# Building the gate-scaled one-hot tiles of the expert gate matrix on the vector engine in experts_in

A Trainium2 kernel in raw Bass, reviewed for correctness before it was run.

## The reference

~~~python
import math
import jax, jax.numpy as jnp
from jax import lax
import numpy as np
D_MODEL = 1024
BATCH = 1
SEQ = 1024
DEPTH = 1
RET_HEADS = 4
RET_HEAD_DIM = 128
RET_WIDTH = RET_HEADS * RET_HEAD_DIM
RET_CHUNK = 128
SWA_Q_HEADS = 8
SWA_KV_HEADS = 2
SWA_HEAD_DIM = 64
SWA_WIDTH = SWA_Q_HEADS * SWA_HEAD_DIM
SWA_KV_WIDTH = SWA_KV_HEADS * SWA_HEAD_DIM
WINDOW = 128
MIX_WIDTH = RET_WIDTH + SWA_WIDTH
IN_COLS = 4 * RET_WIDTH + SWA_WIDTH + 2 * SWA_KV_WIDTH
ROPE_THETA = 10000.0
PEER_HEADS = 8
PEER_N_KEYS = 128
PEER_N_EXPERTS = PEER_N_KEYS * PEER_N_KEYS
PEER_QUERY_DIM = 256
PEER_HALF = PEER_QUERY_DIM // 2
PEER_TOPK = 16
PEER_TOKEN_BLOCK = 128
LN_EPS = 1e-5
GN_EPS = 1e-6
ALPHA = (2.0 * DEPTH) ** 0.25
BETA = (8.0 * DEPTH) ** -0.25
NEG_INF = -1e30
kernel_name = "hymba_retnet_swa_peer_deepnorm"
def layer_norm(x, w, b):
    xf = x.astype(jnp.float32)
    mu = jnp.mean(xf, axis=-1, keepdims=True)
    var = jnp.mean(jnp.square(xf - mu), axis=-1, keepdims=True)
    return ((xf - mu) * lax.rsqrt(var + LN_EPS) * w.astype(jnp.float32) + b.astype(jnp.float32)).astype(x.dtype)
def head_group_norm(y):
    yf = y.astype(jnp.float32)
    mu = jnp.mean(yf, axis=-1, keepdims=True)
    var = jnp.mean(jnp.square(yf - mu), axis=-1, keepdims=True)
    return ((yf - mu) * lax.rsqrt(var + GN_EPS)).astype(y.dtype)
def rotary(x, pos):
    d = x.shape[-1]
    inv = 1.0 / (ROPE_THETA ** (jnp.arange(0, d, 2, dtype=jnp.float32) / d))
    ang = pos.astype(jnp.float32)[:, None] * inv[None, :]
    cos = jnp.cos(ang)[None, :, None, :]
    sin = jnp.sin(ang)[None, :, None, :]
    xf = x.astype(jnp.float32)
    x1, x2 = xf[..., : d // 2], xf[..., d // 2:]
    out = jnp.concatenate([x1 * cos - x2 * sin, x2 * cos + x1 * sin], axis=-1)
    return out.astype(x.dtype)
def retention(q, k, v):
    B, S, H, d = q.shape
    C = RET_CHUNK
    n = S // C
    dt = q.dtype
    log_g = jnp.log(1.0 - 2.0 ** (-5.0 - jnp.arange(H, dtype=jnp.float32)))
    k = k * (d ** -0.5)
    qc = q.reshape(B, n, C, H, d).transpose(0, 3, 1, 2, 4)
    kc = k.reshape(B, n, C, H, d).transpose(0, 3, 1, 2, 4)
    vc = v.reshape(B, n, C, H, d).transpose(0, 3, 1, 2, 4)
    idx = jnp.arange(C, dtype=jnp.float32)
    diff = idx[:, None] - idx[None, :]
    decay = jnp.where(diff[None] >= 0,
                      jnp.exp(jnp.maximum(diff, 0.0)[None] * log_g[:, None, None]), 0.0).astype(dt)
    zeta = jnp.exp((C - 1.0 - idx)[None] * log_g[:, None]).astype(dt)
    xi = jnp.exp((idx + 1.0)[None] * log_g[:, None]).astype(dt)
    g_chunk = jnp.exp(C * log_g)
    scores = jnp.einsum('bhncd,bhnmd->bhncm', qc, kc) * decay[None, :, None]
    y_intra = jnp.einsum('bhncm,bhnme->bhnce', scores, vc)
    chunk_kv = jnp.einsum('bhnmd,bhnme->bhnde', kc * zeta[None, :, None, :, None], vc)
    kv_seq = jnp.moveaxis(chunk_kv, 2, 0)
    gc = g_chunk.astype(kv_seq.dtype)[None, :, None, None]
    def step(state, kv):
        return state * gc + kv, state
    _, prev = lax.scan(step, jnp.zeros_like(kv_seq[0]), kv_seq)
    prev = jnp.moveaxis(prev, 0, 2)
    y_cross = jnp.einsum('bhncd,bhnde->bhnce', qc * xi[None, :, None, :, None], prev)
    y = (y_intra + y_cross).transpose(0, 2, 3, 1, 4).reshape(B, S, H, d)
    return y
def sliding_window_attention(q, k, v, sinks):
    B, S, Hq, d = q.shape
    Hkv = k.shape[2]
    G = Hq // Hkv
    W = WINDOW
    n = S // W
    qb = q.reshape(B, n, W, Hkv, G, d)
    kb = k.reshape(B, n, W, Hkv, d)
    vb = v.reshape(B, n, W, Hkv, d)
    zk = jnp.zeros_like(kb[:, :1])
    kk = jnp.concatenate([jnp.concatenate([zk, kb[:, :-1]], axis=1), kb], axis=2)
    vv = jnp.concatenate([jnp.concatenate([zk, vb[:, :-1]], axis=1), vb], axis=2)
    s = jnp.einsum('bnqhgd,bnkhd->bnhgqk', qb, kk).astype(jnp.float32) * (d ** -0.5)
    qi = jnp.arange(W)[:, None] + W
    kj = jnp.arange(2 * W)[None, :]
    rel = qi - kj
    blk = jnp.arange(n)
    valid = ((rel >= 0) & (rel < W))[None] & ((blk[:, None, None] > 0) | (kj[None] >= W))
    s = jnp.where(valid[None, :, None, None], s, NEG_INF)
    sink = jnp.broadcast_to(sinks.astype(jnp.float32).reshape(Hkv, G)[None, None, :, :, None, None],
                            s.shape[:-1] + (1,))
    p = jax.nn.softmax(jnp.concatenate([s, sink], axis=-1), axis=-1)[..., :-1]
    o = jnp.einsum('bnhgqk,bnkhd->bnqhgd', p.astype(v.dtype), vv)
    return o.reshape(B, S, Hq, d)
def peer_ffn(x, w_pq, sub_keys, u_tab, v_tab):
    B, S, D = x.shape
    T = B * S
    H, K = PEER_HEADS, PEER_TOPK
    xt = x.reshape(T, D)
    q = (xt @ w_pq).reshape(T, H, 2, PEER_HALF)
    s = jnp.einsum('thpd,hpkd->thpk', q, sub_keys)
    s1, i1 = lax.top_k(s[:, :, 0], K)
    s2, i2 = lax.top_k(s[:, :, 1], K)
    cand = (s1[..., :, None] + s2[..., None, :]).reshape(T, H, K * K)
    cand_idx = (i1[..., :, None] * PEER_N_KEYS + i2[..., None, :]).reshape(T, H, K * K)
    top_s, pos = lax.top_k(cand, K)
    idx = jnp.take_along_axis(cand_idx, pos, axis=-1)
    g = jax.nn.softmax(top_s.astype(jnp.float32), axis=-1).astype(x.dtype)
    c = PEER_TOKEN_BLOCK
    nb = T // c
    def block(args):
        xb, ib, gb = args
        ib = ib.reshape(c, H * K)
        gb = gb.reshape(c, H * K)
        u = jnp.take(u_tab, ib, axis=0)
        a = jax.nn.gelu(jnp.einsum('cd,ced->ce', xb, u), approximate=False) * gb
        vsel = jnp.take(v_tab, ib, axis=0)
        return jnp.einsum('ce,ced->cd', a, vsel)
    y = lax.map(block, (xt.reshape(nb, c, D), idx.reshape(nb, c, H, K), g.reshape(nb, c, H, K)))
    return y.reshape(B, S, D)
def setup_inputs(seed: int = 0) -> dict:
    key = jax.random.key(seed)
    ks = jax.random.split(key, 13)
    f32 = jnp.float32
    col_scale = jnp.concatenate([
        jnp.ones((2 * RET_WIDTH,), f32),
        jnp.full((RET_WIDTH,), BETA, f32),
        jnp.ones((RET_WIDTH,), f32),
        jnp.ones((SWA_WIDTH + SWA_KV_WIDTH,), f32),
        jnp.full((SWA_KV_WIDTH,), BETA, f32),
    ])
    x = jax.random.normal(ks[0], (BATCH, SEQ, D_MODEL), f32)
    w_in = jax.random.normal(ks[1], (DEPTH, D_MODEL, IN_COLS), f32) * (D_MODEL ** -0.5) * col_scale
    ret_gn_w = 1.0 + 0.02 * jax.random.normal(ks[2], (DEPTH, RET_WIDTH), f32)
    swa_sinks = 0.5 * jax.random.normal(ks[3], (DEPTH, SWA_Q_HEADS), f32)
    w_out = jax.random.normal(ks[4], (DEPTH, MIX_WIDTH, D_MODEL), f32) * (MIX_WIDTH ** -0.5) * BETA
    ln1_w = 1.0 + 0.02 * jax.random.normal(ks[5], (DEPTH, D_MODEL), f32)
    ln1_b = 0.02 * jax.random.normal(ks[6], (DEPTH, D_MODEL), f32)
    w_pq = jax.random.normal(ks[7], (DEPTH, D_MODEL, PEER_HEADS * PEER_QUERY_DIM), f32) * (D_MODEL ** -0.5)
    peer_sub_keys = jax.random.normal(ks[8], (DEPTH, PEER_HEADS, 2, PEER_N_KEYS, PEER_HALF), f32) * (PEER_HALF ** -0.5)
    peer_u = jax.random.normal(ks[9], (DEPTH, PEER_N_EXPERTS, D_MODEL), f32) * (D_MODEL ** -0.5) * BETA
    peer_v = jax.random.normal(ks[10], (DEPTH, PEER_N_EXPERTS, D_MODEL), f32) * BETA
    ln2_w = 1.0 + 0.02 * jax.random.normal(ks[11], (DEPTH, D_MODEL), f32)
    ln2_b = 0.02 * jax.random.normal(ks[12], (DEPTH, D_MODEL), f32)
    return {"x": x, "w_in": w_in, "ret_gn_w": ret_gn_w, "swa_sinks": swa_sinks, "w_out": w_out,
            "ln1_w": ln1_w, "ln1_b": ln1_b, "w_pq": w_pq, "peer_sub_keys": peer_sub_keys,
            "peer_u": peer_u, "peer_v": peer_v, "ln2_w": ln2_w, "ln2_b": ln2_b}
def reference(x, w_in, ret_gn_w, swa_sinks, w_out, ln1_w, ln1_b, w_pq, peer_sub_keys,
              peer_u, peer_v, ln2_w, ln2_b):
    B, S, D = x.shape
    pos = jnp.arange(S)
    o1 = RET_WIDTH
    splits = [o1, 2 * o1, 3 * o1, 4 * o1, 4 * o1 + SWA_WIDTH, 4 * o1 + SWA_WIDTH + SWA_KV_WIDTH]
    h = x
    for l in range(DEPTH):
        proj = h @ w_in[l]
        rq, rk, rv, rg, sq, sk, sv = jnp.split(proj, splits, axis=-1)
        rq = rotary(rq.reshape(B, S, RET_HEADS, RET_HEAD_DIM), pos)
        rk = rotary(rk.reshape(B, S, RET_HEADS, RET_HEAD_DIM), pos)
        rv = rv.reshape(B, S, RET_HEADS, RET_HEAD_DIM)
        y_ret = head_group_norm(retention(rq, rk, rv)).reshape(B, S, RET_WIDTH) * ret_gn_w[l]
        y_ret = jax.nn.silu(rg) * y_ret
        sq = rotary(sq.reshape(B, S, SWA_Q_HEADS, SWA_HEAD_DIM), pos)
        sk = rotary(sk.reshape(B, S, SWA_KV_HEADS, SWA_HEAD_DIM), pos)
        sv = sv.reshape(B, S, SWA_KV_HEADS, SWA_HEAD_DIM)
        y_swa = sliding_window_attention(sq, sk, sv, swa_sinks[l]).reshape(B, S, SWA_WIDTH)
        mix = jnp.concatenate([y_ret, y_swa], axis=-1) @ w_out[l]
        h = layer_norm(ALPHA * h + mix, ln1_w[l], ln1_b[l])
        ffn = peer_ffn(h, w_pq[l], peer_sub_keys[l], peer_u[l], peer_v[l])
        h = layer_norm(ALPHA * h + ffn, ln2_w[l], ln2_b[l])
    return h
_drawn_inputs = setup_inputs
def setup_inputs(seed=0):
    import zlib
    import numpy as np
    out = dict(_drawn_inputs(seed))
    spreads = {}
    factors = {'ret_gn_w': 5.7, 'swa_sinks': 8.0, 'ln2_w': 2.829, 'ln2_b': 2.887}
    for name, (base, spread) in spreads.items():
        noise = np.random.default_rng([zlib.crc32(name.encode()), seed]).standard_normal(out[name].shape)
        drawn = base * np.exp(spread * noise) if base else spread * noise
        out[name] = __import__('jax').numpy.asarray(drawn.astype(out[name].dtype))
    for name, factor in factors.items():
        out[name] = (out[name] * factor).astype(out[name].dtype)
    return out
~~~

## The kernel before

This version passed the check below.

Parts that the change does not touch are left out, as marked.

~~~python
from contextlib import ExitStack
import numpy as np
import concourse.bass as bass
from concourse import mybir
F32 = mybir.dt.float32
F32R = mybir.dt.float32r
U32 = mybir.dt.uint32
ACT = mybir.ActivationFunctionType
ALU = mybir.AluOpType
AX = mybir.AxisListType
P = 128
D = 1024
T = 1024
KT = D // P
TB = T // P
RH, RD = 4, 128
RW = RH * RD
QH, KVH, SD = 8, 2, 64
G = QH // KVH
SW, SKV = QH * SD, KVH * SD
COLS = 4 * RW + SW + 2 * SKV
ALPHA = 2.0 ** 0.25
LN_EPS, GN_EPS = 1e-5, 1e-6
PH, NK, TOPK = 8, 128, 16
PAIRS = 2 * PH
NEG = -1e30
LOWEST = -3.0e38
GROUP = 4
GT = 32
NG = NK // GROUP
GB = 2
DB = TB - GB
DT = DB * P
def bc(ap, axis, n):
    v = ap.unsqueeze(axis)
    shape = list(v.shape)
# ... lines 37 to 58 left out
def memory(nc, ctx):
    def sb(name, shape, dt=F32):
        return ctx.enter_context(nc.sbuf_tensor(name, shape, dt))
    def bank(name):
        return ctx.enter_context(nc.psum_tensor(name, [P, 512], F32))
    def sem(name):
        return ctx.enter_context(nc.semaphore(name))
    return sb, bank, sem
def project(nc, d):
    chunks = [("rot", 0, 512), ("rot", 512, 512), ("copy", 1024, 512), ("silu", 1536, 512),
              ("rot64", 2048, 512), ("kv", 2560, 256)]
    NB = 4
    OUT = 3
    with ExitStack() as ctx:
# ... lines 73 to 99 left out
        with nc.Block() as block:
# ... lines 101 to 139 left out
            def _(act):
                def split_w(c, k):
                    w = chunks[c][2]
                    act.wait_ge(w_here[k], 16 * (c + 1))
                    if c >= 2:
                        act.wait_ge(tile_done, TB * (c - 1))
                    nc.scalar.activation(w_hi[:, c % 2, k, 0:w], w_raw[:, k, 0:w], ACT.Copy).then_inc(w_his, 1)
                for k in range(KT):
                    act.wait_ge(x_here[k], 16)
                    nc.scalar.activation(x_hi[:, k], x_raw[:, k], ACT.Copy).then_inc(x_his, 1)
                    split_w(0, k)
                for n, (c, tb) in enumerate(tiles):
# ... lines 152 to 206 left out
class Ahead:
    GATES_AHEAD = DT - P
# ... lines 209 to 232 left out
def attend(nc, d, hT_hi, hT_lo, room, spent):
    with ExitStack() as ctx:
# ... lines 235 to 265 left out
        RQ, RK, SQ, SK = b[3], b[4], b[5], b[0]
        RS, Y, KV = b[4], b[5], b[4]
        PV, YT, MIX, HT = b[0], b[1:3], b[6:8], b[6:8]
# ... lines 269 to 289 left out
        with nc.Block() as block:
# ... lines 291 to 435 left out
            def _(act):
                def split_wo(ks):
                    for k in ks:
                        act.wait_ge(wo_here[k % 4], 16 * (k // 4 + 1))
                        nc.scalar.activation(wo_hi[:, k], wo_raw[k % 4][:], ACT.Copy).then_inc(wo_his, 1)
                def turn(i):
                    front, back = parts(i)
                    if front:
                        act.wait_ge(qkT, 4 * i + 1)
                        nc.scalar.activation(rqT[:].rearrange("p h t -> p (h t)"), RQ[:], ACT.Copy).then_inc(q_evac_a, 1)
                        act.wait_ge(qkT, 4 * i + 3)
                        nc.scalar.activation(sqT[:].rearrange("p h t -> p (h t)"), SQ[:], ACT.Copy).then_inc(q_evac_a, 1)
                        if not back:
                            split_wo(range(4))
# ... lines 450 to 454 left out
                        for n in range(4):
                            act.wait_ge(pTs, 4 * i + n + 1)
                            nc.scalar.activation(pT[:, n * 2:n * 2 + 2].rearrange("p h a q -> p (h a q)"), b[n][:],
                                                 ACT.Copy).then_inc(pT_in, 1)
                        if not back:
                            split_wo(range(4, KT))
                    if back:
                        for n in range(2):
                            act.wait_ge(hTs, 2 * i - 1 + n)
                            nc.scalar.activation(hT_hi[:, 4 * n:4 * n + 4, bass.ds((i - 1) * P, P)],
                                                 HT[n][:].rearrange("p (k t) -> p k t", k=4), ACT.Copy).then_inc(hT_his, 1)
                    if front:
                        for n in range(2):
                            act.wait_ge(yTs, 2 * i + n + 1)
                            nc.scalar.activation(yT_hi[:, 4 * n:4 * n + 4].rearrange("p k t -> p (k t)"), YT[n][:],
                                                 ACT.Copy).then_inc(yT_his, 1)
                turns(act, TB + 1, turn)
            @block.gpsimd
            def _(pool):
# ... lines 474 to 478 left out
                def turn(i):
                    front, back = parts(i)
                    if front:
                        pool.wait_ge(qk_here, 32 * i + 32)
                        wait(pool, ret_kv, i)
                        nc.gpsimd.tensor_tensor(kz[:], pj[:, RW:2 * RW].rearrange("p (h c) -> p h c", h=RH),
                                                bc(zeta[:], 2, P), ALU.mult).then_inc(kz_in, 1)
                        pool.wait_ge(q_evac_a, 2 * i + 1)
                        nc.gpsimd.tensor_tensor(rqxT[:], rqT[:], xi[:], ALU.mult).then_inc(rqx_in, 1)
                        if not back:
                            pool.wait_ge(norm_here, 16)
                        pool.wait_ge(v_here, 32 * i + 32)
                        nc.gpsimd.tensor_tensor(pj[:, 3 * RW:4 * RW], pj[:, 3 * RW:4 * RW], gn_w[:],
                                                ALU.mult).then_inc(gate_in, 1)
                        if not back:
                            split_wo(range(4))
# ... lines 495 to 510 left out
            def _(v):
                chain = Chain(v, own)
                link = chain.link
                def turn(i):
                    front, back = parts(i)
                    if front:
# ... lines 517 to 522 left out
                        nc.vector.tensor_tensor(retT[:], RS[:].rearrange("p (h t) -> p h t", h=RH), decayT[:],
                                                ALU.mult).then_inc(ret_sT, 1)
                        for done, n in enumerate((0, 2, 1, 3)):
                            v.wait_ge(swa_s, 4 * i + done + 1)
# ... lines 527 to 532 left out
                        nc.vector.tensor_tensor(sd[:], sinks[:], mx[:], ALU.subtract)
                        nc.vector.tensor_scalar(neg[:], mx[:], -1.0, None, ALU.mult).then_inc(negs, 1)
                    if back:
                        v.wait_ge(x_here, 16 * i)
# ... lines 537 to 563 left out
                    if front:
# ... lines 565 to 569 left out
                        v.wait_ge(gate_in, i + 1)
                        nc.vector.tensor_tensor(ycat[:, 0:RW], ycat[:, 0:RW], pj[:, 3 * RW:4 * RW], ALU.mult)
                        v.wait_ge(exps, i + 1)
                        link(nc.vector.tensor_tensor(den[:], sums[:], sink_e[:], ALU.add))
                        link(nc.vector.reciprocal(rden[:], den[:]))
                        v.wait_ge(pv, i + 1)
                        nc.vector.tensor_tensor(ycat[:, RW:D].rearrange("p (h c) -> p h c", h=QH),
                                                PV[:].rearrange("p (h c) -> p h c", h=QH),
                                                bc(rden[:], 2, SD), ALU.mult).then_inc(y_ready, 1)
                        nc.vector.tensor_copy(v_prev[:], pj[:, COLS - SKV:COLS])
                        if not back:
# ... lines 581 to 604 left out
class TopK:
    def __init__(self, nc, ctx, room):
# ... lines 607 to 609 left out
        room.taken = room.AFTER_WQ
        self.s_cp, self.s_left = room.carve(2, NK), room.carve(2, NK)
        self.cand, self.cand_left = room.carve(TOPK, TOPK), room.carve(TOPK * TOPK)
        self.pick = room.carve(2, PH // 2 * TOPK, TOPK)
# ... lines 614 to 621 left out
    def top16(self, link, values, left, out, index):
# ... lines 623 to 627 left out
        link(nc.vector.max_index(index[:, 8:16], out[:, 8:16], left))
    def side(self, link, p, h, scores):
        self.top16(link, scores, self.s_left[:, p], self.top[:, p], self.top_i[:, p, h])
    def pairs(self, link, h):
        nc = self.nc
        link(nc.vector.tensor_tensor(self.cand[:], bc(self.top[:, 0], 2, TOPK), bc(self.top[:, 1], 1, TOPK), ALU.add))
        self.top16(link, self.cand[:].rearrange("p a b -> p (a b)"), self.cand_left[:], self.best[:, h], self.pos[:, h])
    def gaps(self):
        return self.nc.vector.tensor_tensor(self.gap[:], self.best[:], bc(self.best[:, :, 0], 2, TOPK), ALU.subtract)
    def names(self, link, half):
        nc = self.nc
        hs = slice(half * PH // 2, (half + 1) * PH // 2)
        nc.vector.tensor_scalar(self.ab[:, 0], self.pos[:, hs], 4, None, ALU.logical_shift_right)
        link(nc.vector.tensor_scalar(self.ab[:, 1], self.pos[:, hs], 15, None, ALU.bitwise_and))
        link(nc.vector.tensor_tensor(self.pick[:], bc(self.ab[:].rearrange("p a h k -> p a (h k)"), 3, TOPK),
                                     bc(bc(self.places[:], 1, PH // 2 * TOPK), 1, 2), ALU.is_equal))
        for a in range(2):
            last = nc.vector.tensor_tensor(self.pick[:, a].rearrange("p (h k) c -> p h k c", k=TOPK),
                                           self.pick[:, a].rearrange("p (h k) c -> p h k c", k=TOPK),
                                           bc(self.top_i[:, a, hs], 2, TOPK), ALU.mult)
        link(last)
        link(nc.vector.tensor_reduce(self.found[:, 0:2, hs, :].rearrange("p a h k -> p a (h k)"),
# ... lines 650 to 652 left out
    def gates(self, link):
        nc = self.nc
        link(nc.vector.tensor_reduce(self.gap_sum[:], self.gap_e[:], AX.X, ALU.add))
        link(nc.vector.reciprocal(self.gap_r[:], self.gap_sum[:]))
        link(nc.vector.tensor_tensor(self.found[:, 2], self.gap_e[:], bc(self.gap_r[:], 2, TOPK), ALU.mult))
class ExpertTiles:
    def __init__(self, nc, ctx):
# ... lines 660 to 669 left out
    def hi(self, e):
        self.nc.scalar.activation(self.u_hi[e][:], self.u_raw[e][:], ACT.Copy).then_inc(self.u_hi_in[e], 1)
    def lo(self, e):
        self.nc.gpsimd.tensor_tensor(self.u_lo[e][:], self.u_raw[e][:], self.u_hi[e][:].bitcast(F32),
                                     ALU.subtract).then_inc(self.u_lo_in[e], 1)
def score(nc, d, hT_hi, hT_lo, tk, tiles, ahead):
    HT = T // 2
    with ExitStack() as ctx:
        sb, bank, sem = memory(nc, ctx)
        keysT = sb("keysT", [P, PAIRS, NK])
        w_raw = ahead.wq_raw
        w_hi = [sb(f"wq_hi{p}", [P, KT, P], F32R) for p in range(2)]
        w_lo = [sb(f"wq_lo{p}", [P, KT, P], F32R) for p in range(2)]
        qT = [sb(f"qT{p}", [P, T]) for p in range(2)]
        s_out = sb("s_out", [P, TB, 2, NK])
        q_ps = [[bank(f"q_ps{p}{a}") for a in range(2)] for p in range(2)]
        s_ps = [[bank(f"s_ps{p}{a}") for a in range(2)] for p in range(2)]
# ... lines 687 to 694 left out
        with nc.Block() as block:
# ... lines 696 to 742 left out
            def _(act):
                def split_w(h, p):
                    act.wait_ge(w_here[p], 16 * h + 16)
                    wait(act, q_done, 4 * h - 2 + 2 * p)
                    nc.scalar.activation(w_hi[p][:], w_raw[p], ACT.Copy).then_inc(w_his, 1)
                def query(h, p):
                    act.wait_ge(q_done, 4 * h + 2 * p + 1)
                    nc.scalar.activation(qT[p][:, 0:HT], q_ps[p][0][:], ACT.Copy).then_inc(q_act, 1)
                def scores(h, p):
                    act.wait_ge(s_done, 4 * h + 2 * p + 1)
                    wait(act, s_stored, 16 * h)
                    wait(act, s_taken, h)
                    nc.scalar.activation(s_out[:, 0:4, p], s_ps[p][0][:].rearrange("p (t k) -> p t k", k=NK),
                                         ACT.Copy).then_inc(s_act, 1)
                def turn(h):
                    last = isinstance(h, int) and h == PH - 1
# ... lines 759 to 783 left out
            def _(v):
# ... lines 785 to 793 left out
                def scores(h, p):
                    v.wait_ge(s_done, 4 * h + 2 * p + 2)
                    wait(v, s_stored, 16 * h)
                    nc.vector.tensor_copy(s_out[:, 4:8, p],
                                          s_ps[p][1][:].rearrange("p (t k) -> p t k", k=NK)).then_inc(s_dve, 1)
                def turn(h):
                    last = h == PH - 1
# ... lines 801 to 808 left out
                    v.wait_ge(s_act, 2 * h + 2)
                    link(nc.vector.tensor_scalar(tk.s_cp[:], s_out[:, 0], 1.0, None, ALU.mult))
                    nc.vector.engine_nop().then_inc(s_taken, 1)
                    for p in range(2):
                        tk.side(link, p, h, tk.s_cp[:, p])
                    tk.pairs(link, h)
                    chain.restart()
                for p in range(2):
                    split_w(0, p)
                v.wait_ge(places_here, 16)
                for h in range(PH):
                    turn(h)
                tk.gaps().then_inc(gaps, 1)
                for half in range(2):
                    tk.names(link, half)
                v.wait_ge(exps, 1)
                tk.gates(link)
def experts_in(nc, d, hT_hi, hT_lo, tk, tiles, ahead):
    HT = DT // 2
    Q = PH // 2
    RING = 3
    PER_TURN = GB * PH * TOPK // TB
    with ExitStack() as ctx:
        sb, bank, sem = memory(nc, ctx)
        ident, iota = tiles.ident, tiles.iota
        u_raw, u_hi, u_lo = tiles.u_raw, tiles.u_hi, tiles.u_lo
        z_sb = [sb(f"z_sb{e}", [P, DT]) for e in range(2)]
        s_in = [sb(f"s_in{j}", [P, 2, NK]) for j in range(2)]
        iT, gT = sb("iT", [P, 2, P]), sb("gT", [P, P])
        hot2 = [sb(f"hot2_{g}", [P, 4, NK]) for g in range(2)]
        hot1 = [sb(f"hot1_{g}", [P, 4, NK]) for g in range(2)]
        hot1_g = [sb(f"hot1_g{g}", [P, 4, NK]) for g in range(2)]
        g_sb = [sb(f"g_sb{b}", [P, NK, GT]) for b in range(2)]
        rows_in = ahead.rows + [sb(f"u_rows{i}", [P, D]) for i in range(RING - len(ahead.rows))]
        h_own = sb("h_own", [P, GB, D])
        z_ps = [[bank(f"z_ps{e}{a}") for a in range(2)] for e in range(2)]
        g_ps = [ctx.enter_context(nc.psum_tensor(f"g_ps{g}", [P, 4, NK], F32)) for g in range(2)]
        near = ctx.enter_context(nc.psum_tensor("near", [P, 512], F32))
        iota_ps, iT_ps, gT_ps = near[:, 0:NK], near[:, P:3 * P].rearrange("p (a t) -> p a t", a=2), near[:, 3 * P:]
        const_here, u_here, u_hi_in, u_lo_in = tiles.const_here, tiles.u_here, tiles.u_hi_in, tiles.u_lo_in
        z_done = [sem(f"z_done{e}") for e in range(2)]
        z_read = [sem(f"z_read{e}") for e in range(2)]
        z_stored = [sem(f"z_stored{e}") for e in range(2)]
        s_here = [sem(f"s_here{j}") for j in range(2)]
        s_taken = [sem(f"s_taken{j}") for j in range(2)]
        gaps, exps = sem("gaps"), sem("exps4")
        found_in, found_T = sem("found_in"), sem("found_T")
        hot_in = [sem(f"hot_in{g}") for g in range(2)]
        hot_g_in = [sem(f"hot_g_in{g}") for g in range(2)]
        g_done = [sem(f"g_done{g}") for g in range(2)]
        g_read = [sem(f"g_read{g}") for g in range(2)]
        g_stored = [sem(f"g_stored{b}") for b in range(2)]
        picked_in, h_here = sem("picked_in"), sem("h_own_here")
        row_here = [sem(f"u_row_here{i}") for i in range(RING)]
        row_used = sem("u_row_used")
        own = sem("own_dve4")
        with nc.Block() as block:
            @block.sync
            def _(sp):
                scores = d["scores"].rearrange("n h p k -> (n h) p k")
                sp.dma_start(h_own[:], d["h"].rearrange("n p c -> p n c")[:, 0:GB]).then_inc(h_here, 16)
                for m in range(Q * TB):
                    for j in range(2):
                        if m < Q * (TB - 1):
                            wait(sp, s_taken[j], m)
                            sp.dma_start(s_in[j][:], scores[2 * m + j + PH].rearrange(
                                "p (a k) -> p a k", a=2)).then_inc(s_here[j], 16)
                        for e in range(2):
                            if 2 * m + j:
                                sp.wait_ge(u_lo_in[e], 2 * m + j)
                                sp.dma_start(u_raw[e][:], d["uT"][4 * m + 2 * j + e]).then_inc(u_here[e], 16)
                    n = m - Q * (TB - 1)
                    if n == 0:
                        sp.wait_ge(found_in, TB - 1)
                    if n in (0, 1):
                        for e in range(2):
                            sp.wait_ge(z_stored[e], 16 * 2)
                        sp.dma_start(ahead.z_in[:, 2 * n:2 * n + 2],
                                     d["z"].rearrange("n e t -> e n t")[:, 2 * n:2 * n + 2]).then_inc(ahead.z_here, 16)
                        sp.dma_start(ahead.v_raw[n][:], d["v"][n]).then_inc(ahead.v_here[n], 16)
                    elif n in (2, 3):
                        for b in range(2):
                            sp.wait_ge(g_stored[b], 16 * Q * (DB - 1) // 2)
                        half = ahead.GATES_AHEAD // GT // 2
                        c = slice((n - 2) * half, (n - 1) * half)
                        sp.dma_start(ahead.g_in[:, c], d["gates"].rearrange("c e i t -> e c (i t)")[:, c, 0:GROUP * GT]
                                     ).then_inc(ahead.z_here, 16)
            @block.tensor
            def _(pe):
                pe.wait_ge(const_here, 32)
                def z_half(m, n):
                    j, e, a = n // 4, n // 2 % 2, n % 2
                    if a == 0:
                        pe.wait_ge(u_lo_in[e], 2 * m + j + 1)
                        wait(pe, z_read[e], 2 * (2 * m + j))
                    cols = slice(GB * P + a * HT, GB * P + (a + 1) * HT)
                    o = z_ps[e][a][:, 0:HT]
                    for k in range(KT):
                        nc.tensor.matmul(o, u_hi[e][:, k], hT_hi[:, k, cols], start=(k == 0), stop=False)
                        nc.tensor.matmul(o, u_hi[e][:, k], hT_lo[:, k, cols], start=False, stop=False)
                        last = nc.tensor.matmul(o, u_lo[e][:, k], hT_hi[:, k, cols], start=False, stop=(k == KT - 1))
                    last.then_inc(z_done[e], 1)
                def gates(gm, n):
                    g = n % 2
                    pe.wait_ge(hot_g_in[g], 4 * gm + n // 2 + 1)
                    wait(pe, g_read[g], 4 * gm + n // 2)
                    for t in range(4):
                        last = nc.tensor.matmul(g_ps[g][:, t], hot2[g][:, t], hot1_g[g][:, t], start=True, stop=True)
                    last.then_inc(g_done[g], 1)
                for s in range(TB):
                    for q in range(Q):
                        m, gm = s * Q + q, (s - GB) * Q + q
                        z_half(m, 0)
                        if q == 0 and s >= GB:
                            pe.wait_ge(found_in, s)
                            wait(pe, g_read[0], 4 * gm)
                            for n in range(3):
                                last = nc.tensor.transpose(g_ps[0][:, n], tk.found[:, n].rearrange("p h k -> p (h k)"),
                                                           ident[:])
                            last.then_inc(found_T, 1)
                        for n in range(1, 8):
                            z_half(m, n)
                            if s >= GB:
                                gates(gm, n - 1)
                        if s >= GB:
                            gates(gm, 7)
            @block.scalar
            def _(act):
                def split_u(m, i):
                    e, j = i % 2, i // 2
                    act.wait_ge(u_here[e], 16 * (2 * m + j + 1))
                    wait(act, z_done[e], 2 * (2 * m + j))
                    tiles.hi(e)
                def store_gates(gm):
                    b = gm % 2
                    act.wait_ge(g_read[0], 4 * gm + 4)
                    act.wait_ge(g_read[1], 4 * gm + 4)
                    act.dma_start(d["gates"][gm], g_sb[b][:]).then_inc(g_stored[b], 16)
                def scale_hot(gm, n):
                    g, t0 = n % 2, gm % Q * GT + 4 * n
                    act.wait_ge(hot_in[g], 4 * gm + n // 2 + 1)
                    for t in range(4):
                        last = nc.scalar.activation(hot1_g[g][:, t], hot1[g][:, t], ACT.Copy,
                                                    scale=gT[:, t0 + t:t0 + t + 1])
                    last.then_inc(hot_g_in[g], 1)
                def take_gates(gm, n):
                    g, b = n % 2, gm % 2
                    act.wait_ge(g_done[g], 4 * gm + n // 2 + 1)
                    if n == 0:
                        wait(act, g_stored[b], 16 * (gm // 2))
                    nc.scalar.activation(g_sb[b][:, :, 4 * n:4 * n + 4].rearrange("p i t -> p t i"), g_ps[g][:],
                                         ACT.Copy).then_inc(g_read[g], 1)
                for s in range(TB):
                    for q in range(Q):
                        m, gm = s * Q + q, (s - GB) * Q + q
                        for n in range(8):
                            j, e, a = n // 4, n // 2 % 2, n % 2
                            if a == 0 and 4 * m + n // 2 < NK - 1:
                                split_u(m, n // 2 + 1)
                            act.wait_ge(z_done[e], 2 * (2 * m + j) + a + 1)
                            if a == 0:
                                wait(act, z_stored[e], 16 * (2 * m + j))
                            nc.scalar.activation(z_sb[e][:, a * HT:(a + 1) * HT], z_ps[e][a][:, 0:HT],
                                                 ACT.Copy).then_inc(z_read[e], 1)
                            if a == 1:
                                act.wait_ge(z_read[e], 2 * (2 * m + j) + 2)
                                act.dma_start(d["z"][4 * m + 2 * j + e], z_sb[e][:]).then_inc(z_stored[e], 16)
                            if s < TB - 1 and q == Q - 1 and n == 6:
                                act.wait_ge(gaps, s + 1)
                                tk.exp().then_inc(exps, 1)
                            if s >= GB:
                                scale_hot(gm, n)
                                if n:
                                    take_gates(gm, n - 1)
                                if n == 1 and gm:
                                    store_gates(gm - 1)
                        if s >= GB:
                            take_gates(gm, 7)
                store_gates(Q * DB - 1)
                for e in range(2):
                    act.wait_ge(z_stored[e], 16 * NK // 2)
                    act.wait_ge(g_stored[e], 16 * Q * DB // 2)
            @block.gpsimd
            def _(pool):
                def split_u(m, i):
                    e, j = i % 2, i // 2
                    pool.wait_ge(u_hi_in[e], 2 * m + j + 1)
                    tiles.lo(e)
                def gather(i):
                    b, slot, r = i // (PH * TOPK), i % (PH * TOPK), i % RING
                    if slot == 0:
                        pool.wait_ge(picked_in, b + 1)
                    wait(pool, row_used, i - RING + 1)
                    nc.gpsimd.indirect_dma_start(
                        out=rows_in[r][:], out_offset=None, in_=d["u"],
                        in_offset=bass.IndirectOffsetOnAxis(ap=ahead.picked[:, b, slot:slot + 1], axis=0)
                    ).then_inc(row_here[r], 16)
                for s in range(TB):
                    for q in range(Q):
                        m = s * Q + q
                        for n in range(8):
                            if n % 2 == 0 and 4 * m + n // 2 < NK - 1:
                                split_u(m, n // 2 + 1)
                            gather(s * PER_TURN + q * 8 + n)
            @block.vector
            def _(v):
# ... lines 1015 to 1017 left out
                v.wait_ge(h_here, 16)
                link(nc.vector.tensor_copy(iota_ps, iota[:]))
                def keep_picked(b):
                    found = tk.found[:].rearrange("p a h k -> p a (h k)")
                    nc.vector.tensor_copy(ahead.picked_g[:, b], found[:, 2])
                    link(nc.vector.scalar_tensor_tensor(ahead.picked[:, b], found[:, 0], float(NK), found[:, 1],
                                                        ALU.mult, ALU.add))
                    nc.vector.engine_nop().then_inc(picked_in, 1)
                def top_piece(s, q, n):
                    m, j, piece = s * Q + q, n // 3, n % 3
                    if j < 2:
                        h = 2 * q + j
                        if piece == 0:
                            v.wait_ge(s_here[j], 16 * (m + 1))
                            tk.side(link, 0, h, s_in[j][:, 0])
                        elif piece == 1:
                            tk.side(link, 1, h, s_in[j][:, 1])
                            nc.vector.engine_nop().then_inc(s_taken[j], 1)
                        else:
                            tk.pairs(link, h)
                            if h == PH - 1:
                                tk.gaps().then_inc(gaps, 1)
                    elif n == 6 and q % 2:
                        tk.names(link, q // 2)
                    elif n == 7 and q == Q - 1:
                        v.wait_ge(exps, s + 1)
                        tk.gates(link)
                def make_hot(gm, n):
                    g, t0 = n % 2, gm % Q * GT + 4 * n
                    wait(v, g_done[g], 4 * gm + n // 2)
                    for hot, side in ((hot2, 1), (hot1, 0)):
                        last = nc.vector.tensor_tensor(hot[g][:], bc(iota_ps, 1, 4), bc(iT[:, side, t0:t0 + 4], 2, NK),
                                                       ALU.is_equal)
                    last.then_inc(hot_in[g], 1)
                def dot(i):
                    b, slot, r = i // (PH * TOPK), i % (PH * TOPK), i % RING
                    v.wait_ge(row_here[r], 16 * (i // RING + 1))
                    wait(v, row_used, i)
                    nc.vector.tensor_tensor_reduce(rows_in[r][:], rows_in[r][:], h_own[:, b], 1.0, 0.0, ALU.mult, ALU.add,
                                                   ahead.z_rows[:, b, slot:slot + 1]).then_inc(row_used, 1)
                for s in range(TB):
                    if s < GB:
                        keep_picked(s)
                    else:
                        v.wait_ge(found_T, s - GB + 1)
                        nc.vector.tensor_copy(iT[:], g_ps[0][:, 0:2])
                        link(nc.vector.tensor_copy(gT[:], g_ps[0][:, 2]))
                    for q in range(Q):
                        m, gm = s * Q + q, (s - GB) * Q + q
                        for n in range(8):
                            if s >= GB:
                                make_hot(gm, n)
                            if s < TB - 1:
                                top_piece(s, q, n)
                            dot(s * PER_TURN + q * 8 + n)
                        chain.restart()
                    if s < TB - 1:
                        nc.vector.engine_nop().then_inc(found_in, 1)
def experts_out(nc, d, ahead):
    RING = 4
    ROWS = GB * PH * TOPK
    with ExitStack() as ctx:
        sb, bank, sem = memory(nc, ctx)
        z_in = [ahead.z_in, sb("z_in1", [P, GROUP, DT])]
        g_in = [ahead.g_in, sb("g_in1", [P, DT // GT, GROUP * GT])]
        v_raw = ahead.v_raw
        v_hi = [sb(f"v_hi{p}", [P, GROUP, D], F32R) for p in range(2)]
        v_lo = [sb(f"v_lo{p}", [P, GROUP, D], F32R) for p in range(2)]
        a_hi, a_lo = sb("a_hi", [P, GROUP, DT], F32R), sb("a_lo", [P, GROUP, DT], F32R)
        y = sb("y", [P, TB, D])
        rows_in = ahead.rows + [sb(f"v_rows{i}", [P, D]) for i in range(RING - len(ahead.rows))]
        a_rows = sb("a_rows", [P, GB, PH * TOPK])
        st, mv = sb("st5", [P, 2, 6]), sb("mv5", [P, TB, 2])
        var, rstd, minus_half = sb("var5", [P, TB]), sb("rstd5", [P, TB]), sb("minus_half5", [P, 1])
# ... lines 1092 to 1108 left out
        BANKS = 2 * DB
# ... lines 1110 to 1119 left out
        with nc.Block() as block:
            @block.sync
            def _(sp):
# ... lines 1123 to 1127 left out
                def load_v(r, first=0):
                    for i in range(first, GROUP):
                        wait(sp, v_lo_in[i % 2], 2 * r + i // 2)
                        sp.dma_start(v_raw[i % 2][:], d["v"][GROUP * r + i]).then_inc(v_here[i % 2], 16)
                c = slice(ahead.GATES_AHEAD // GT, DT // GT)
                sp.dma_start(g_in[0][:, c], d["gates"].rearrange("c e i t -> e c (i t)")[:, c, 0:GROUP * GT]
                             ).then_inc(rest_here, 16)
                load_v(0, first=2)
# ... lines 1136 to 1168 left out
            def _(act):
                nc.scalar.activation(a_rows[:], ahead.z_rows[:], ACT.Gelu).then_inc(rows_gelu, 1)
                for r in range(NG):
                    p = r % 2
                    def hi(s):
                        act.wait_ge(prod_in, DB * r + s + 1)
                        wait(act, y_done, BANKS * (r - 1) + 2 * s + 2)
                        nc.scalar.activation(a_hi[:, :, tokens(s)], z_in[p][:, :, tokens(s)],
                                             ACT.Copy).then_inc(a_hi_in, 1)
                    if r:
                        act.wait_ge(z_here[p], 32 * ((r + 1) // 2))
# ... lines 1180 to 1183 left out
                    for s in range(DB):
                        nc.scalar.activation(z_in[p][:, :, tokens(s)], z_in[p][:, :, tokens(s)],
                                             ACT.Gelu).then_inc(gelu_in, 1)
                        if s < GROUP:
                            act.wait_ge(v_here[s % 2], 16 * (2 * r + s // 2 + 1))
                            nc.scalar.activation(v_hi[p][:, s], v_raw[s % 2][:], ACT.Copy).then_inc(v_hi_in[s % 2], 1)
                        if s:
                            hi(s - 1)
# ... lines 1192 to 1218 left out
            def _(v):
                chain = Chain(v, own)
                link = chain.link
                def finish(s):
# ... lines 1223 to 1230 left out
                    link(nc.vector.scalar_tensor_tensor(y[:, s], y[:, s], mv[:, s, 0:1], ln[:, 0],
                                                        ALU.subtract, ALU.mult))
                    v.wait_ge(rstd_in, n + 1)
                    nc.vector.scalar_tensor_tensor(y[:, s], y[:, s], rstd[:, s:s + 1], ln[:, 1],
                                                   ALU.mult, ALU.add).then_inc(y_in, 1)
                def add_row(i):
                    b, slot = i % GB, i // GB
                    v.wait_ge(row_here[i % RING], 16 * (i // RING + 1))
                    wait(v, added[b], slot)
                    nc.vector.scalar_tensor_tensor(y[:, b], rows_in[i % RING][:], a_rows[:, b, slot:slot + 1], y[:, b],
                                                   ALU.mult, ALU.add).then_inc(added[b], 1)
                def product(r, s):
                    p = r % 2
                    v.wait_ge(gelu_in, DB * r + s + 1)
                    zs = z_in[p][:, :, tokens(s)].rearrange("p i (c t) -> p i c t", t=GT)
                    gs = g_in[p][:, 4 * s:4 * s + 4].rearrange("p c (i t) -> p i c t", t=GT)
                    nc.vector.tensor_tensor(zs, zs, gs, ALU.mult).then_inc(prod_in, 1)
                def lo(r, s):
                    p = r % 2
# ... lines 1250 to 1259 left out
                for r in range(NG):
                    for s in range(DB):
# ... lines 1262 to 1266 left out
                        if r == 0 and s == 0:
                            v.wait_ge(rows_gelu, 1)
                            link(nc.vector.tensor_tensor(a_rows[:], a_rows[:], ahead.picked_g[:], ALU.mult))
                            v.wait_ge(h_here, 16)
                            nc.vector.tensor_scalar(y[:], y[:], ALPHA, None, ALU.mult).then_inc(h_scaled, 1)
                            v.wait_ge(h_scaled, 1)
                        for i in spread(r, s):
# ... lines 1274 to 1282 left out
def build(nc, d):
    spent = project(nc, d)
    with ExitStack() as ctx:
        ahead = Ahead(nc, ctx)
        with ExitStack() as inner:
            hT_hi = inner.enter_context(nc.sbuf_tensor("hT_hi", [P, KT, T], F32R))
            hT_lo = inner.enter_context(nc.sbuf_tensor("hT_lo", [P, KT, T], F32R))
# ... lines 1290 to 1295 left out
def tables():
# ... lines 1297 to 1306 left out
    decay = np.where(diff[None] >= 0, np.exp(np.maximum(diff, 0)[None] * log_g[:, None, None]), 0.0)
    scale = RD ** -0.5
    q, k = np.arange(P)[:, None] + P, np.arange(2 * P)[None, :]
    seen = (q - k >= 0) & (q - k < P)
    return {
        "rope": rope(RD), "rope64": rope(SD),
        "decayT": np.ascontiguousarray(decay.transpose(2, 0, 1) * scale).astype(f),
        "zeta": (np.exp((P - 1.0 - idx)[:, None] * log_g[None]) * scale).astype(f),
        "xi": rows(np.exp((idx + 1.0)[None] * log_g[:, None]).astype(f)),
        "masks": np.stack([np.where(seen & (k >= P), 0.0, NEG), np.where(seen, 0.0, NEG)], axis=1).astype(f),
# ... lines 1317 to 1321 left out
def kernel(x, w_in, ret_gn_w, swa_sinks, w_out, ln1_w, ln1_b, w_pq, peer_sub_keys,
# ... lines 1323 to 1350 left out
    d = {n: nc.dram_tensor(f"in_{n}", t.shape, F32, kind="ExternalInput").ap() for n, t in arrays.items()}
    for n, shape in (("proj", (T, COLS)), ("h", (TB, P, D)), ("scores", (TB, PH, P, 2 * NK)),
                     ("z", (NK, P, DT)), ("gates", (DT // GT, P, NK, GT))):
        d[n] = nc.dram_tensor(n, shape, F32, kind="Internal").ap()
    d["out"] = nc.dram_tensor("out", (T, D), F32, kind="ExternalOutput").ap()
# ... lines 1356 to 1359 left out
~~~

## The change

The per-token gate matrices come from matmuls of two one-hot tiles, one of which is scaled by the gate values. The scaling moves from four small scalar-engine activations per group to one broadcast multiply on the vector engine, with the transposed gates kept in the spare columns of the `near` PSUM bank. This drops one cross-engine hop and the `hot_g_in` semaphores, and lets `hot1` shrink to a single scratch tile. The gate matrices should come out unchanged.

~~~diff
--- before.py
+++ after.py
@@ -833,11 +833,11 @@
         ident, iota = tiles.ident, tiles.iota
         u_raw, u_hi, u_lo = tiles.u_raw, tiles.u_hi, tiles.u_lo
         z_sb = [sb(f"z_sb{e}", [P, DT]) for e in range(2)]
         s_in = [sb(f"s_in{j}", [P, 2, NK]) for j in range(2)]
-        iT, gT = sb("iT", [P, 2, P]), sb("gT", [P, P])
+        iT = sb("iT", [P, 2, P])
         hot2 = [sb(f"hot2_{g}", [P, 4, NK]) for g in range(2)]
-        hot1 = [sb(f"hot1_{g}", [P, 4, NK]) for g in range(2)]
+        hot1 = sb("hot1", [P, 4, NK])
         hot1_g = [sb(f"hot1_g{g}", [P, 4, NK]) for g in range(2)]
         g_sb = [sb(f"g_sb{b}", [P, NK, GT]) for b in range(2)]
         rows_in = ahead.rows + [sb(f"u_rows{i}", [P, D]) for i in range(RING - len(ahead.rows))]
         h_own = sb("h_own", [P, GB, D])
@@ -853,9 +853,8 @@
         s_taken = [sem(f"s_taken{j}") for j in range(2)]
         gaps, exps = sem("gaps"), sem("exps4")
         found_in, found_T = sem("found_in"), sem("found_T")
         hot_in = [sem(f"hot_in{g}") for g in range(2)]
-        hot_g_in = [sem(f"hot_g_in{g}") for g in range(2)]
         g_done = [sem(f"g_done{g}") for g in range(2)]
         g_read = [sem(f"g_read{g}") for g in range(2)]
         g_stored = [sem(f"g_stored{b}") for b in range(2)]
         picked_in, h_here = sem("picked_in"), sem("h_own_here")
@@ -909,9 +908,9 @@
                         last = nc.tensor.matmul(o, u_lo[e][:, k], hT_hi[:, k, cols], start=False, stop=(k == KT - 1))
                     last.then_inc(z_done[e], 1)
                 def gates(gm, n):
                     g = n % 2
-                    pe.wait_ge(hot_g_in[g], 4 * gm + n // 2 + 1)
+                    pe.wait_ge(hot_in[g], 4 * gm + n // 2 + 1)
                     wait(pe, g_read[g], 4 * gm + n // 2)
                     for t in range(4):
                         last = nc.tensor.matmul(g_ps[g][:, t], hot2[g][:, t], hot1_g[g][:, t], start=True, stop=True)
                     last.then_inc(g_done[g], 1)
@@ -943,15 +942,8 @@
                     b = gm % 2
                     act.wait_ge(g_read[0], 4 * gm + 4)
                     act.wait_ge(g_read[1], 4 * gm + 4)
                     act.dma_start(d["gates"][gm], g_sb[b][:]).then_inc(g_stored[b], 16)
-                def scale_hot(gm, n):
-                    g, t0 = n % 2, gm % Q * GT + 4 * n
-                    act.wait_ge(hot_in[g], 4 * gm + n // 2 + 1)
-                    for t in range(4):
-                        last = nc.scalar.activation(hot1_g[g][:, t], hot1[g][:, t], ACT.Copy,
-                                                    scale=gT[:, t0 + t:t0 + t + 1])
-                    last.then_inc(hot_g_in[g], 1)
                 def take_gates(gm, n):
                     g, b = n % 2, gm % 2
                     act.wait_ge(g_done[g], 4 * gm + n // 2 + 1)
                     if n == 0:
@@ -976,9 +968,8 @@
                             if s < TB - 1 and q == Q - 1 and n == 6:
                                 act.wait_ge(gaps, s + 1)
                                 tk.exp().then_inc(exps, 1)
                             if s >= GB:
-                                scale_hot(gm, n)
                                 if n:
                                     take_gates(gm, n - 1)
                                 if n == 1 and gm:
                                     store_gates(gm - 1)
@@ -1044,12 +1035,13 @@
                         tk.gates(link)
                 def make_hot(gm, n):
                     g, t0 = n % 2, gm % Q * GT + 4 * n
                     wait(v, g_done[g], 4 * gm + n // 2)
-                    for hot, side in ((hot2, 1), (hot1, 0)):
-                        last = nc.vector.tensor_tensor(hot[g][:], bc(iota_ps, 1, 4), bc(iT[:, side, t0:t0 + 4], 2, NK),
-                                                       ALU.is_equal)
-                    last.then_inc(hot_in[g], 1)
+                    link(nc.vector.tensor_tensor(hot1[:], bc(iota_ps, 1, 4), bc(iT[:, 0, t0:t0 + 4], 2, NK),
+                                                 ALU.is_equal))
+                    nc.vector.tensor_tensor(hot2[g][:], bc(iota_ps, 1, 4), bc(iT[:, 1, t0:t0 + 4], 2, NK), ALU.is_equal)
+                    nc.vector.tensor_tensor(hot1_g[g][:], hot1[:], bc(gT_ps[:, t0:t0 + 4], 2, NK),
+                                            ALU.mult).then_inc(hot_in[g], 1)
                 def dot(i):
                     b, slot, r = i // (PH * TOPK), i % (PH * TOPK), i % RING
                     v.wait_ge(row_here[r], 16 * (i // RING + 1))
                     wait(v, row_used, i)
@@ -1060,9 +1052,9 @@
                         keep_picked(s)
                     else:
                         v.wait_ge(found_T, s - GB + 1)
                         nc.vector.tensor_copy(iT[:], g_ps[0][:, 0:2])
-                        link(nc.vector.tensor_copy(gT[:], g_ps[0][:, 2]))
+                        link(nc.vector.tensor_copy(gT_ps, g_ps[0][:, 2]))
                     for q in range(Q):
                         m, gm = s * Q + q, (s - GB) * Q + q
                         for n in range(8):
                             if s >= GB:
~~~

## The check

The check is the build for the chip, then a run in the instruction-level simulator with its race detector on. The run must end, and the outputs must be finite and agree with the reference within bounds. The ways it can end:

A. it passes
B. a data race: two accesses to the same memory (SBUF, PSUM or DRAM) that nothing orders, a PSUM bank conflict among them
C. a semaphore race: a wait that different increments can meet, or an increment or clear that is not ordered with a wait and can change what the wait sees
D. deadlock or hang: instructions wait on each other for ever, whether the build finds the cycle, the simulator stops, or the run times out
E. NaN or inf turns up in an output or on the way
F. wrong values: finite, but they differ from the reference by more than the check allows
G. a read of memory that was never written or still holds another tile's data, or an access out of bounds
H. the build refuses the kernel: no space, an operand or instruction that the hardware rules do not allow, or a check of the builder such as low-precision accumulation
I. the chip stops the program with an error

## The review, before the run

**Least trusted place: the single `hot1` tile.** `make_hot(n)` writes it, and the multiply of the same call reads it. `make_hot(n+1)` then overwrites it.
- The read after write is closed by `link(nc.vector.tensor_tensor(hot1[:], ...))`, used throughout for dependent vector instructions. The `hot2` compare between them does not touch `hot1`.
- The write after read is not closed by a semaphore on every trip. At s = 7 there is no `top_piece`. For s in 2..6, n = 6 on even q and n = 7 on q < 3 also do no linked work.
- On those trips, apart from `chain.restart()` after n = 7, whose wait reaches only the last linked instruction, only `dot(i)` lies between. Its `wait(v, row_used, i)` covers dot i-1, which precedes the multiply. The wait on `g_done` covers gates(n-1), not multiply n.
- So the order rests on one engine's program order. VectorE is a strict FIFO, and the Trainium skill's vector page reports stale data for a same-engine read after write, not for a later write overtaking an earlier read. This should hold, unless the detector demands a semaphore here too.

**`hot2[g]`, `hot1_g[g]`.** The vector engine writes both and PE reads both. PE now waits on `hot_in[g]`, raised by the multiply, the last of the three instructions. The old code already let a later vector instruction's increment cover the earlier `hot2` write. Reuse is guarded by `wait(v, g_done[g], 4 * gm + n // 2)`: n = 2 waits for 4gm+1, which is gates(gm, 0). For n = 0 it waits for 4gm, which is gates(gm-1, 6).

**Counts.** Each parity of n gets four increments per gm. After (gm, n) the value is 4gm + n//2 + 1, exactly PE's wait. The last one, gm = 23 and n = 7, gives 96 on both sides. No `hot_g_in` use remains.

**`gT_ps`.** It is `near[:, 3 * P:]`, 128 fp32 columns apart from `iota_ps` in columns 0..127. Only the vector engine touches the `near` bank, so no bank conflict arises.
- The linked copy writes all 128 columns before the first `make_hot`, so nothing unwritten is read.
- The next s rewrites it after `found_T`. PE raises that only after gates(gm-1, 7), which waited for the last multiply.

**`g_ps[0]`.** PE transposes into it, the vector engine copies out, then gates(gm, 0) overwrites. PE waits for the first `hot_in[0]` of that gm, raised after the linked copies. ACT reads it only after `g_done`, and PE still waits on `g_read`.

**Edges lost with `scale_hot`.** ACT no longer waits on `hot_in`, and PE no longer waits on ACT through `hot_g_in`. `z_ps` keeps its `z_read` wait, `u_hi`/`u_lo` keep `u_lo_in` and `z_done`, and `g_sb` keeps `g_stored`. `tk.exp` keeps `gaps`/`exps`. None leaned on the removed hop.

**Deadlock.** PE's wait on ACT becomes a wait on the vector step that fed ACT. The added link waits only on the instruction just issued. No new cycle appears.

**`own`.** Each q with s >= GB has eight more links, each waited for at once, so `chain.restart()` meets no outstanding increment from them. At s = 7 links now occur inside the q loop, as they already do for smaller s.

**Operands.** Each compare takes `iota_ps` from PSUM and `iT` from SBUF. The multiply takes `hot1` from SBUF and `gT_ps` from PSUM. That respects the skill's PSUM limit of one PSUM tensor input per VectorE instruction. The copy into `gT_ps` has one PSUM input and an fp32 output. All tiles start at partition 0.

**Shapes and values.** `bc(gT_ps[:, t0:t0 + 4], 2, NK)` is [128, 4, 128], matching `hot1`. The largest t0 is 96 + 28 = 124, so the slice ends at 128. Slot stays on partitions and token on the free axis, as in the old `scale=gT[:, t0 + t:...]`. The product is 1·g or 0·g in fp32, as before.

**Space.** SBUF falls by 2.5 KiB per partition, two semaphores go, and PSUM stays at seven banks.

A 0.86, B 0.07, C 0.01, D 0.01, E 0.01, F 0.01, G 0.01, H 0.02, I 0.00

Forecast: A.

## The result

The version failed with a data race.

~~~text
RaceCondition: Single-core race (core 0)
WRITE(hot1) without proper synchronization with prior op READ(hot1) which is DVE instruction #1234, but this WRITE is only synchronized with DVE instructions through #1232.
Prior Instruction I-15878 : DVE TensorTensor out=[dt.float32@hot1_g0_set:[[512, 128], [1, 512]]] in=[dt.float32@hot1_set:[[512, 128], [1, 512]], dt.float32@near_set+408:[[512, 128], [1, 4], [0, 128]]] op=AluOpType.mult  update:S[hot_in0]++1
Current Instruction I-15883 : DVE TensorTensor wait:S[g_done1]>=3 out=[dt.float32@hot1_set:[[512, 128], [1, 512]]] in=[dt.float32@near_set:[[512, 128], [0, 4], [1, 128]], dt.float32@iT_set+28:[[256, 128], [1, 4], [0, 128]]] op=AluOpType.is_equal  update:S[own_dve4]++1
~~~

## The repair

A later version passed the same check. Against the failing version:

~~~diff
--- before.py
+++ after.py
@@ -1030,18 +1030,20 @@
                                 tk.gaps().then_inc(gaps, 1)
                     elif n == 6 and q % 2:
                         tk.names(link, q // 2)
                     elif n == 7 and q == Q - 1:
                         v.wait_ge(exps, s + 1)
                         tk.gates(link)
                 def make_hot(gm, n):
                     g, t0 = n % 2, gm % Q * GT + 4 * n
                     wait(v, g_done[g], 4 * gm + n // 2)
+                    p = 1 - g
+                    wait(v, hot_in[p], 4 * gm + (n + 1) // 2)
                     link(nc.vector.tensor_tensor(hot1[:], bc(iota_ps, 1, 4), bc(iT[:, 0, t0:t0 + 4], 2, NK),
                                                  ALU.is_equal))
                     nc.vector.tensor_tensor(hot2[g][:], bc(iota_ps, 1, 4), bc(iT[:, 1, t0:t0 + 4], 2, NK), ALU.is_equal)
                     nc.vector.tensor_tensor(hot1_g[g][:], hot1[:], bc(gT_ps[:, t0:t0 + 4], 2, NK),
                                             ALU.mult).then_inc(hot_in[g], 1)
                 def dot(i):
                     b, slot, r = i // (PH * TOPK), i % (PH * TOPK), i % RING
                     v.wait_ge(row_here[r], 16 * (i // RING + 1))
                     wait(v, row_used, i)
~~~

## Why

**The fault.** The change turned `hot1` from two tiles into one, `hot1 = sb("hot1", [P, 4, NK])`, and moved its reader from the scalar engine to the vector engine. Each `make_hot` now writes `hot1` with the first compare and reads it in the last multiply. Nothing in `make_hot` makes the next call's write wait for that read.

**Placing the message.** The writing compare reads `iT_set+28`, so t0 = 28, which gives n = 7 and gm % Q = 0. Its wait `S[g_done1]>=3` equals 4·gm + 7//2, so gm = 0. That is s = 2, q = 0. The reading multiply takes `near_set+408`; `gT_ps` begins at 384, so t0 = 24, n = 6. The pair is the multiply of n = 6 and the compare of n = 7.

**What stands between them.**
- `top_piece(2, 0, 6)` issues nothing: j = 2, and `n == 6 and q % 2` is false for q = 0.
- `dot` waits on `row_here`, which a gather raises, and on `wait(v, row_used, i)`, which covers only the previous dot, issued before the n = 6 group.
- `wait(v, g_done[g], 4 * gm + n // 2)` has value 3 on g = 1. It proves that gates(0, 5) is done, and so the n = 5 multiply, not the n = 6 one.
- The n = 6 `link` waits for its own compare of `hot1`. If the three instructions of the group are numbered in a row, that compare is #1232, the `hot2` compare #1233 and the multiply #1234. This fits "only synchronized with DVE instructions through #1232". The body of `link` is not printed, so the numbering is an inference.

For n = 0 to 5, `top_piece` issues linked vector work after the multiply. Waiting on a later vector instruction evidently counts for earlier ones, since the detector speaks of instructions "through" a number. So n = 6 to 7 of the first gm is the first trip with no such cover, and the report names exactly that trip.

The former code had `hot1[g]` by parity, read by the scalar engine. Its reuse two calls later was covered by `g_done[g]`, since gates(n-2) had waited for `hot_g_in`, raised after the read. With one tile, the reuse distance is one call and that wait is one call short.

**The repair.** The line that works is `wait(v, hot_in[p], 4 * gm + (n + 1) // 2)` with p = 1 - g.
- The previous call, n - 1, leaves `hot_in[p]` at 4·gm + (n - 1)//2 + 1, which is the same number.
- For n = 7, gm = 0 it waits for `hot_in[0]` ≥ 4, and the n = 6 multiply makes the fourth increment.
- For n = 0 it waits for `hot_in[1]` ≥ 4·gm, the count after n = 7 of the previous gm.

Since `hot_in` is raised by the multiply itself, the new compare cannot begin before the last read of `hot1` is complete. It is a true ordering edge, not a way around the checker. The line `p = 1 - g` only names the parity. The repair has no other lines.

Keeping two `hot1` tiles by parity should also have served, because `g_done[g]` then covers the reuse (not run).

**Not settled.** The run stopped at the race, so whether its values would have been right is not shown. The quoted report names one pair; later uncovered trips follow from the code only.

## On a chip

Probably only the checker objects: the write follows the read in one vector queue, which the Trainium skill's PSUM page calls strict FIFO, and by the code a whole `dot` lies between them. The skill's vector page measures stale data for a same-engine read after write and says one intervening vector instruction removed it, but it measures no write after read from one instruction to the next. So harmlessness on the chip is likely and not shown.

## The review in hindsight

The review found the fault and chose another letter. It named the single `hot1` tile as the least trusted place, listed "n = 6 on even q", which is the trip in the report, and showed that `row_used` and `g_done` do not cover the multiply.

The wrong step was to conclude "This should hold" from "So the order rests on one engine's program order. VectorE is a strict FIFO", two statements that are right in themselves. It took an argument about the chip as an answer to a check that includes a race detector. "This should hold, unless the detector demands a semaphore here too" left the deciding question open, and B got 0.07.

The code leaned the other way. In `TopK`, the last reader of a reused scratch tile is itself linked: `link(nc.vector.max_index(index[:, 8:16], out[:, 8:16], left))` for `left`, and the reduce after `pick` (its input line is not printed). The new multiply was the reader of a reused scratch tile that carried no link and, on the trips without linked work, had no later wait that covers it.

## What to carry to other kernels

When a change puts a tile's writer and reader on one engine, or cuts a tile from two copies to one, recompute which earlier call the reuse wait proves finished. Here a wait by parity reached two calls back while the reuse had moved to one call back. This race detector did not accept program order on one vector queue for a write after a read, so for such a reuse check which wait, direct or through another engine, proves that the reader has finished. Check the trips where optional work drops out, since linked work in between can hide the gap on all the others.
